# A change to a kernel

A Trainium2 kernel in Tile. Each change is traced through the code before it is run; then its result is given, and at the end why.

## The inputs

From the reference program:

~~~python
D_MODEL = 2048
BATCH = 1
SEQ = 256
DEPTH = 1
HEAD_DIM = 128
N_ATTN_HEADS = 8
ATTN_WIDTH = N_ATTN_HEADS * HEAD_DIM
N_CONV_GROUPS = 8
CONV_CH = N_CONV_GROUPS * HEAD_DIM
MIX_WIDTH = ATTN_WIDTH + CONV_CH
IN_COLS = 3 * ATTN_WIDTH + 2 * CONV_CH
CONV_K = 31
MOBA_BLOCK = 256
MOBA_TOPK = 3
Q_CHUNK = 128
D_FF = -(-8 * D_MODEL // (3 * 256)) * 256
N_MOD = 6
RMS_EPS = 1e-6
LN_EPS = 1e-5
NEG_INF = -1e30
CTX_LEN = 256
GRID_W = 64
N_MIXERS = 3
MIXER_NA = 0
MIXER_GMLP = 1
MIXER_CONV = 2
NA_HEADS = 16
HEAD_DIM_2 = D_MODEL // NA_HEADS
WIN_H = 8
WIN_W = 16
QROWS = 2
GM_WIDTH = 2 * D_MODEL
GM_GROUPS = 16
GM_GROUP_DIM = GM_WIDTH // GM_GROUPS
GM_CHUNK = 128
FFN_DIM = 5504
EPS = 1e-6
_drawn_inputs = setup_inputs
def setup_inputs(seed=0):
    out = dict(first_inputs(seed))
    for name, value in second_inputs(seed + 1).items():
        if name != "x":
            out[name + "_2"] = value
    return out
def setup_inputs(seed=0):
    import zlib
    import numpy as np
    out = dict(_drawn_inputs(seed))
    spreads = {}
    factors = {'mix_pre_g': 8.0,
     'mix_post_g': 8.0,
     'conv_b': 5.942,
     'conv_ln_g': 8.0,
     'conv_ln_b': 8.0,
     'ffn_pre_g': 7.252,
     'ffn_post_g': 8.0,
     'norm_mix_g_2': 8.0,
     'b_ada_2': 3.362,
     'na_q_g_2': 8.0,
     'na_k_g_2': 8.0,
     'na_rpb_2': 8.0,
     'ffn_conv_b_2': 42.974,
     'norm_ffn_g_2': 8.0}
    for name, (base, spread) in spreads.items():
        noise = np.random.default_rng([zlib.crc32(name.encode()), seed]).standard_normal(out[name].shape)
        drawn = base * np.exp(spread * noise) if base else spread * noise
        out[name] = __import__('jax').numpy.asarray(drawn.astype(out[name].dtype))
    for name, factor in factors.items():
        out[name] = (out[name] * factor).astype(out[name].dtype)
    return out
~~~

## The kernel

This version passes the check below. Parts that the changes do not touch are left out, as marked.

~~~python
from collections import deque
from contextlib import ExitStack
import concourse.bass as bass
import concourse.tile as tile
from concourse import mybir
from concourse.masks import make_identity
from concourse._compat import with_exitstack
F32 = mybir.dt.float32
F32R = mybir.dt.float32r
AF = mybir.ActivationFunctionType
ALU = mybir.AluOpType
AX = mybir.AxisListType
PSUM = bass.MemoryType.PSUM
P = 128
D = 2048
KD = D // P
T = 256
# ... lines 18 to 24 stand in the diff
        first = (nk + 1) // 2
        self.halves = [(0, first), (first, nk)] if nk > 1 else [(0, 1)]
class Raw:
    def __init__(self, src, fn, ncols=2048):
        self.src, self.fn, self.nk, self.ncols = src, fn, 2048 // ncols, ncols
        self.early = False
class Call:
    def __init__(self, fn):
        self.fn = fn
class Phase(Call):
    def __init__(self, name, fn):
        self.name, self.fn = name, fn
@with_exitstack
def blocks_kernel(ctx: ExitStack, tc: tile.TileContext, A, out):
    nc = tc.nc
    cpool = ctx.enter_context(tc.tile_pool(name="cpool", bufs=1))
    big = ctx.enter_context(tc.tile_pool(name="big", bufs=1))
    wpool = ctx.enter_context(tc.tile_pool(name="wpool", bufs=1))
    sp = ctx.enter_context(tc.tile_pool(name="sp", bufs=1))
    pmain = ctx.enter_context(tc.tile_pool(name="pmain", bufs=2, space=PSUM))
    dram = ctx.enter_context(tc.tile_pool(name="dram", bufs=1, space=bass.MemoryType.DRAM))
    paux = ctx.enter_context(tc.tile_pool(name="paux", bufs=1, space=PSUM))
    ctx.enter_context(tc.manual_schedule())
    uid = [0]
    def nm(s):
        uid[0] += 1
        return f"{s}_{uid[0]}"
    def bigt(tag, dt=F32, shape=(P, KD, T)):
        return big.tile(list(shape), dt, tag=tag, name=nm(tag))
    def st(tag, shape, bufs=1, dt=F32):
        return sp.tile(list(shape), dt, tag=tag, name=nm(tag), bufs=bufs)
    def aux():
        return paux.tile([P, 512], F32, tag="a", name=nm("a"), bufs=3)
# ... lines 58 to 62 left out
    def act(o, i, f=AF.Copy, scale=1.0, bias=None, **kw):
        if f in (AF.Ln, AF.Exp):
            log_exp_table()
        elif f in (AF.Silu, AF.Sigmoid):
            table[0] = f
        if bias is None:
            nc.scalar.activation(o, i, f, scale=scale, **kw)
        else:
            nc.scalar.activation(o, i, f, bias=bias, scale=scale, **kw)
    tt = nc.vector.tensor_tensor
    ts = nc.vector.tensor_scalar
    stt = nc.vector.scalar_tensor_tensor
    def split(hi, lo, src):
        act(hi, src)
        tt(lo, src, hi.bitcast(F32), ALU.subtract)
    ident = cpool.tile([P, P], F32, tag="ident", name="ident")
    make_identity(nc, ident)
    ones = cpool.tile([P, P], F32, tag="ones", name="ones")
# ... lines 81 to 107 left out
    vec = {}
# ... lines 109 to 121 left out
        [("fcw2", rows(A["ffn_conv_w_2"][0, 2]))],
        [("fcb", rows(A["ffn_conv_b_2"][0]))],
    ]
    rows_t = bigt("mhi", shape=(P, 32, P))
# ... lines 126 to 132 stand in the diff
        ps = aux()
        nc.tensor.transpose(ps[:, :n], rows_t[:n, gi, :], ident[:n, :n])
        col = cpool.tile([P, n], F32, tag=f"vcol{gi}", name=f"vcol{gi}")
        nc.vector.tensor_copy(col, ps[:, :n])
        o = 0
        for name, a in groups[gi]:
            vec[name] = col[:, o:o + a.shape[0]]
            o += a.shape[0]
    load_cols(0)
# ... lines 142 to 151 stand in the diff
    raw_slots = [(wpool.tile([P, 2048], F32, tag=f"raw{i}", name=f"raw{i}"), None) for i in range(RAW_BUFS)]
    def release(it):
        raw_slots.append(it.slot)
    def more_slots(tag):
        t = bigt(tag, shape=(P, 2, 2048))
        return [t[:, 0, :], t[:, 1, :]]
    def run_items():
        raws = deque(it for it in items if not isinstance(it, Call))
        phase = None
        for it in items:
            if isinstance(it, Phase):
                phase = it.name
            it.phase = phase
        seq, nh = deque(), 0
        for it in raws:
            it.raw = None
            if isinstance(it, WTile):
                it.h0 = nh
                it.parts = [None] * len(it.halves)
                for h in range(len(it.halves)):
                    seq.append((it, h))
                    nh += 1
# ... lines 174 to 179 stand in the diff
                it = raws[0]
                usable = [x for x in raw_slots if x[1] in (None, it.phase)]
                if not usable:
                    return
                raws.popleft()
# ... lines 185 to 190 left out
        def splits(upto):
            while state["split"] < upto and seq:
# ... lines 193 to 209 left out
                hv = hi[:, :w].rearrange("p (k c) -> p k c", c=it.ncols)
                lv = lo[:, :w].rearrange("p (k c) -> p k c", c=it.ncols)
# ... lines 212 to 217 left out
        for it in items:
# ... lines 219 to 224 left out
            elif isinstance(it, Raw) and it.early:
                if seq and seq[0][0] is it:
                    seq.popleft()
                    if not it.fn(it.raw):
                        release(it)
                    pump()
            elif isinstance(it, Raw):
                assert it.raw is not None
                if not it.fn(it.raw):
                    release(it)
                pump()
# ... lines 236 to 248 stand in the diff
                        budget -= cost
                        f()
    class Unit:
        def __init__(self, done):
            self.ps, self.done, self.banks = None, done, set()
            self.left = 0
        def tile(self):
            if self.ps is None:
                self.ps = pmain.tile([P, 1024], F32, tag="m", name=nm("m"))
            return self.ps
        def mm(self, c0, w, lhsT, rhs, last):
            ps = self.tile()
            b = c0 // 512
            nc.tensor.matmul(ps[:, c0:c0 + w], lhsT, rhs, start=b not in self.banks,
                             stop=last, skip_group_check=True)
            self.banks.add(b)
# ... lines 265 to 268 left out
    def feat_mms(u, hv, lv, ncols, klist, ktot, xs, cbase, part=None):
# ... lines 270 to 273 left out
        for n, (m, (a, kx, pos)) in enumerate(steps):
            last = pos == ktot - 1
            ws = slice(m * P, (m + 1) * P)
            for xh, xl, off in xs:
                c0 = cbase(m) + off
# ... lines 279 to 283 left out
    def feat_unit(groups, korder, xs, done, part=None):
        u = Unit(done)
        ktot = len(korder)
        tiles = []
        nk = min(2048 // groups[0][2], ktot)
        for kb in range(0, ktot, nk):
            ks = korder[kb:kb + nk]
            for ap, c0, ncols, cbase in groups:
                def mm(it, h, ks=ks, kb=kb, ncols=ncols, cbase=cbase):
                    a, b = it.halves[h]
                    hv, lv = it.parts[h]
                    feat_mms(u, hv, lv, ncols,
                             [(i - a, ks[i][1], kb + i) for i in range(a, b)],
                             ktot, xs(), cbase,
                             part if b + kb == ktot else None)
                    if h == len(it.halves) - 1:
                        u.finish()
                r = ks[0][0]
                assert [k[0] for k in ks] == list(range(r, r + len(ks)))
# ... lines 303 to 313 stand in the diff
                for i in range(a, b):
                    k = kb + i
                    for xh, xl, t, col in xs():
# ... lines 317 to 323 stand in the diff
        u.left = len(tiles)
        return tiles
    full = [(k, k) for k in range(KD)]
    def rsqrt(ps, scale, eps, shape, tag, on_act=False):
        n = shape[1]
        s = st(tag + "s", [P, 512])[:, :n]
        r = st(tag + "r", [P, 512])[:, :n]
        act(s, ps, AF.Ln, scale=scale, bias=eps[:, 0:1])
        act(r, s, AF.Exp, scale=-0.5)
# ... lines 333 to 335 left out
        else:
            ts(ps, ps, scale, eps[:, 0:1], ALU.mult, ALU.add)
            tt(s, r, r, ALU.mult)
        stt(s, s, -0.5, ps, ALU.mult, ALU.mult)
        stt(r, s, 1.5, r, ALU.add, ALU.mult)
        return r
# ... lines 342 to 351 stand in the diff
            v = pt.rearrange("p (b j r) -> p j b r", b=4, j=4)
# ... lines 353 to 358 stand in the diff
            nc.tensor.matmul(ps[32 * j:32 * j + 32, :], c, raw[:, 512 * j:512 * j + 512],
                             start=start, stop=stop)
    def ada_items(ap, chunk, step):
        res = []
        for k in range(KD):
            it = Raw(ap[k * P:(k + 1) * P, chunk * D:(chunk + 1) * D], None)
            it.fn = lambda raw, k=k, it=it: step(it, raw, k)
# ... lines 366 to 390 stand in the diff
        def step(it, raw, k):
            if k == 0:
                box["ps"] = paux.tile([P, 512], F32, tag="ada", name=nm("ada"), bufs=1)
            ada_mms(box["ps"], cols(k), raw, k == 0, k == KD - 1)
# ... lines 395 to 401 stand in the diff
        def f():
            for g in fns:
                g()
# ... lines 405 to 414 stand in the diff
        return vec["b_ada_2"][:, i * KD:(i + 1) * KD]
    def scale_col(name, g, sc):
        t = cpool.tile([P, KD], F32, tag=name, name=name)
        stt(t, sc, 1.0, g, ALU.add, ALU.mult)
        return t
    def prod_col(name, a, b):
        t = cpool.tile([P, KD], F32, tag=name, name=name)
        tt(t, a, b, ALU.mult)
        return t
# ... lines 424 to 449 stand in the diff
    def other_cols():
# ... lines 451 to 461 stand in the diff
            k = k0 + i
            act(hh[:, k, :], src[:, i, :], AF.Identity, scale=a[:, k:k + 1], bias=b[:, k:k + 1])
            ts(tmp[:, i, :], src[:, i, :], a[:, k:k + 1], b[:, k:k + 1], ALU.mult, ALU.add)
        tt(hl[:, k0:k0 + n, :], tmp, hh[:, k0:k0 + n, :].bitcast(F32), ALU.subtract)
# ... lines 466 to 529 stand in the diff
    def conv_tap(n, tap):
        cv, u = box["cv"][:, 0, n, :], box["cv"][:, 1, n, :]
        if tap == 30:
            act(cv, u, AF.Identity, scale=cw(30, n), bias=vec["conv_b"][:, n:n + 1])
        else:
# ... lines 535 to 541 stand in the diff
                nc.tensor.matmul(ps[:, :T], ones, cv[:, i, n, :], start=n == 0, stop=n == 7)
            return ps[:, :T]
        def mean():
            b["mu"] = st("mu", [P, T])
            act(b["mu"], total(0), scale=1.0 / 1024)
        def center(q):
            n = slice(4 * q, 4 * q + 4)
            tt(cv[:, 0, n, :], cv[:, 0, n, :], wide(b["mu"]), ALU.subtract)
            act(cv[:, 1, n, :], cv[:, 0, n, :], AF.Square)
        def var():
            r = rsqrt(total(1), 1.0 / 1024, eps5, [P, T], "h")
            b["r"] = st("mu", [P, T])
            nc.vector.tensor_copy(b["r"], r)
        def finish(q):
            n = slice(2 * q, 2 * q + 2)
            tt(cv[:, 0, n, :], cv[:, 0, n, :], wide(b["r"], 2), ALU.mult)
# ... lines 558 to 588 stand in the diff
                sb = b["s"]
                mx = st("mx", [P, 2], bufs=4)
                b["sm"] = sm = st("sm", [P, 2], bufs=4)
                nc.vector.tensor_reduce(mx[:, 0:1], sb[:, 0:P], AX.X, ALU.max, negate=True)
                nc.vector.tensor_reduce(mx[:, 1:2], sb[:, P:384], AX.X, ALU.max, negate=True)
                act(sb[:, 0:P], sb[:, 0:P], AF.Exp, bias=mx[:, 0:1], accum_out=sm[:, 0:1])
                act(sb[:, P:384], sb[:, P:384], AF.Exp, bias=mx[:, 1:2], accum_out=sm[:, 1:2])
            def n(j=j, b=b):
                sb, sm = b["s"], b["sm"]
                nc.vector.reciprocal(sm, sm)
                ts(sb[:, 0:P], sb[:, 0:P], sm[:, 0:1], None, ALU.mult)
                ts(sb[:, P:384], sb[:, P:384], sm[:, 1:2], None, ALU.mult)
            def t(j=j, b=b):
                ps = aux()
                for i in range(3):
# ... lines 604 to 613 stand in the diff
                                 skip_group_check=True)
                split(mh[:, h, :], ml[:, h, :], ps[:, 0:T])
            heads.append((s, e, n, t, o))
        (s0, e0, n0, t0, o0), (s1, e1, n1, t1, o1) = heads
        return [s0, slot(e0, s1), slot(n0, e1), slot(t0, n1), slot(o0, t1), o1]
    def v1_done(hp):
        def f(ps):
            box["v1"] = qkv[:, 4:6, :]
# ... lines 622 to 641 stand in the diff
            act(box["acc"], src, AF.Square)
            return
        sq = st("k4", [P, 1024], bufs=2)
        act(sq, src, AF.Square)
        acc = box["acc"]
        def add():
            tt(acc, acc, sq, ALU.add)
# ... lines 649 to 654 left out
    def ssq_part(b, src):
        if b == 0:
            flush()
            log_exp_table()
            box["tot"] = aux()
        tot = box["tot"][:, :T]
        sq = st("k4", [P, 1024], bufs=2)[:, :512]
        act(sq, src, AF.Square)
        if b == 0:
            nc.tensor.matmul(tot, ones, box["acc"][:, :T], start=True, stop=False)
        for i in range(2):
# ... lines 666 to 673 stand in the diff
        ps = aux()[:, :T]
        for n in (4, 4, 4, 2, 1, 1):
            gs = slice(k, k + n)
            tt(y[:, gs, :], y[:, gs, :], wide(r, n), ALU.mult)
            tt(box["x"][:, gs, :], box["x"][:, gs, :], y[:, gs, :], ALU.add)
            act(y[:, gs, :], box["x"][:, gs, :], AF.Square)
            for i in range(k, k + n):
                nc.tensor.matmul(ps, ones, y[:, i, :], start=i == 0, stop=i == KD - 1)
            k += n
        return inv_rms(ps)
    def pre_norm(r, hh, hl, a, b):
        y, k = box["y"], 0
        for n in (1, 1, 2, 4, 4, 4):
            gs = slice(k, k + n)
# ... lines 688 to 704 stand in the diff
        return [(box["mh"], box["ml"], 0)]
    def finish_mix():
        while conv_q:
            conv_q.popleft()[1]()
        conv_rate[0] = 0
    def with_gain(y, src, gain, k0, n):
# ... lines 711 to 713 left out
        def f(ps):
            if j == 0:
                box["y"] = bigt("y")
                box["A1"] = prod_col("A1", mod1[:, 2, :], vec["mix_post_g"])
            ssq(j, ps)
            y, a = box["y"], box["A1"]
            bg.append(lambda: with_gain(y, ps, a, 4 * j, 4))
# ... lines 721 to 725 left out
    w_out = A["w_out"][0]
    units = [feat_unit([(w_out, 512 * j, 512, lambda m: m * T)], full, mx,
                       w_out_done(j) if j < 3 else lambda ps: None, w_out_part if j == 3 else None)
             for j in range(4)]
# ... lines 730 to 747 stand in the diff
        box["mh"], box["ml"] = t[:, 0:8, :], t[:, 8:16, :]
    w_gate, w_up, w_down = A["w_gate"][0], A["w_up"][0], A["w_down"][0]
    def up1_done(i, n):
        def f(ps):
            w = n * T
            sg = st("k4", [P, 1024], bufs=2)
            act(sg[:, :w], ps[:, :w], AF.Silu)
            tt(sg[:, :w], sg[:, :w], ps[:, 512:512 + w], ALU.mult)
            mh, ml = box["mh"], box["ml"]
            bg.append(lambda: split(mh[:, i:i + n, :], ml[:, i:i + n, :],
                                    sg[:, :w].rearrange("p (a t) -> p a t", a=n)))
        return f
    def down1_done(j, part):
        def f(ps):
# ... lines 762 to 764 left out
            pv = ps.rearrange("p (a t) -> p a t", a=4)
# ... lines 766 to 776 left out
    def down1_part(ps, b):
        y = box["y"]
        yf = y[:, 12 + 2 * b:14 + 2 * b, :].rearrange("p a t -> p (a t)")
        tt(yf, yf, ps[:, 512 * b:512 * b + 512], ALU.add)
        ssq_part(b, yf)
# ... lines 782 to 791 stand in the diff
        for i in range(0, c1 - c0, 2):
            c = (c0 + i) * P
            work += feat_unit([(w_gate, c, 256, lambda m: m * T),
                               (w_up, c, 256, lambda m: 512 + m * T)], full, hx, up1_done(i, 2))
        if part == 5:
            items += spread(work, side)
            work = []
# ... lines 799 to 808 left out
    def ctx_load(it, raw, i):
        b = {}
        tk = slice(i * P, (i + 1) * P)
# ... lines 812 to 823 left out
        def chunks(q):
            gs = slice(4 * q, 4 * q + 4)
# ... lines 826 to 829 left out
            pv = ps.rearrange("p (a t) -> p a t", a=4)
# ... lines 831 to 833 left out
        def parts(q):
            gs = slice(4 * q, 4 * q + 4)
            split(box["ch"][:, gs, tk], box["cl"][:, gs, tk], b[q])
        rest = ([lambda: chunks(0)]
# ... lines 838 to 845 left out
    extra = []
    for i in range(2):
        it = Raw(A["ctx_2"][0, i * P:(i + 1) * P, :], None)
        it.fn = lambda raw, i=i, it=it: ctx_load(it, raw, i)
# ... lines 850 to 879 left out
    def head_norm(sq, src, gain, dst, order=grid):
        ps = aux()
        nc.tensor.matmul(ps, ones, sq, start=True, stop=True)
# ... lines 883 to 894 left out
        def f(ps):
            flush()
            sq = st("k4", [P, 1024], bufs=2)
            act(sq[:, :512], ps[:, :512], AF.Square)
            bg.append(lambda: head_norm(sq[:, :512], ps[:, :512], gq, qn.rearrange("p a t -> p (a t)"), rev))
            bg.extend(attn2_stages(hp))
        return f
    def attn2_stages(hp):
        b = {}
        out_ = box["o"] if hp < 7 else None
        def s(j, i):
            ps = aux()
            nc.tensor.matmul(ps, qn[:, j, i * P:(i + 1) * P], kn[:, j, :], start=True, stop=True)
            b[j, i] = sb = st("s1", [P, 512], bufs=3)
            e0 = 2 - 2 * i
            tt(sb[:, :T].rearrange("p (e c) -> p e c", e=4), ps[:, :T].rearrange("p (e c) -> p e c", e=4),
               box["bias"][:, j, e0:e0 + 4, :], ALU.add)
            act(sb[:, T:], ps[:, T:])
            if i == 1 and j == 1 and hp < 7:
                load_bias(hp + 1)
        def e(j, i):
            sb = b[j, i]
# ... lines 917 to 930 left out
        def o(j):
            ps = aux()
            for c in range(4):
                nc.tensor.matmul(ps[:, :T], vn[:, c, j * P:(j + 1) * P], b["pt"][:, c, :],
                                 start=c == 0, stop=c == 3)
            h = 2 * hp + j
            if hp < 7:
                act(rev(out_[:, h, :]), grid(ps[:, :T]))
            else:
                split(rev(box["mh"][:, h, :]), rev(box["ml"][:, h, :]), grid(ps[:, :T]))
        blocks = [(0, 0), (0, 1), (1, 0), (1, 1)]
        res = []
# ... lines 943 to 957 left out
    def first_k_unit(c0):
        u = Unit(k2_done)
        tiles = []
        def mm(it, h):
            me = tiles.index(it)
            hv, lv = it.parts[h]
            def go(it, h, xs):
                a, b = it.halves[h]
                hv, lv = it.parts[h]
                k0 = 8 * tiles.index(it)
# ... lines 968 to 979 left out
        for kb in (0, 8):
            tiles.append(WTile(wsrc(w_qkv, kb, 8, c0, 256), 8, 256, mm))
        return list(tiles)
    def start_o():
        box["mh"], box["ml"] = bigt("hhi", F32R), bigt("hlo", F32R)
        for g in range(3):
            gs = slice(4 * g, 4 * g + 4)
            split(box["mh"][:, gs, :], box["ml"][:, gs, :], box["o"][:, gs, :])
# ... lines 988 to 994 stand in the diff
            k_tiles = first_k_unit(2048)
        else:
            k_tiles = feat_unit([(w_qkv, 2048 + c, 256, lambda m: m * 512)], full, lat_ctx, k2_done)
        v_tiles = tok_unit(w_qkv, 4096 + c, 256, lat_ctx_tok, v2_done)
        v_tiles[0].pops = (2, 1)
        q_tiles = feat_unit([(w_qkv, c, 256, lambda m: m * T)], full, hx, q2_done(hp))
# ... lines 1001 to 1016 left out
        def f(ps):
            for m in range(4):
                k = 4 * j + m
                stt(box["x"][:, k, :], ps[:, m * T:(m + 1) * T], mod2[:, 2, k:k + 1], box["x"][:, k, :], ALU.mult, ALU.add)
            ssq(j, box["x"][:, 4 * j:4 * j + 4, :].rearrange("p a t -> p (a t)"))
# ... lines 1022 to 1044 left out
    FC = 43
    def up2_done(c, i, n):
        def f(ps):
            z = st("k4", [P, 1024], bufs=2).rearrange("p (a t) -> p a t", a=4)
            for g in range(2):
                for m in range(n):
                    ch = g * FC + c + m
# ... lines 1052 to 1056 left out
            mh, ml = box["mh"], box["ml"]
# ... lines 1058 to 1073 left out
        def f(ps):
            for m in range(4):
                k = 4 * j + m
                stt(box["x"][:, k, :], ps[:, m * T:(m + 1) * T], mod2[:, 5, k:k + 1], box["x"][:, k, :], ALU.mult, ALU.add)
            if part == 5:
                bg.append(lambda: store_out(4 * j, 4))
# ... lines 1080 to 1085 left out
    for part, (c0, c1) in enumerate([(0, 8), (8, 16), (16, 24), (24, 32), (32, 38), (38, 43)]):
        items.append(Call(lambda: alloc_hidden("hhi")))
        work = []
# ... lines 1089 to 1122 left out
~~~

## The check

Each version is built for the chip and then run in the instruction-level simulator with its race detector on. The run must end, and the outputs must be finite and agree with the reference within bounds. A version can fail by a data race, a semaphore race, a deadlock, NaN or inf, wrong values, a read of memory that it has not written, or a refusal by the build. The simulator fills memory that was never written with NaN and refuses most reads of bytes that still belong to an earlier tile. Tile gives a tile its slot at its first write; tiles of one tag take their slots in the order in which the code first writes them, while other ready work may be reordered; a deadlock over slots is found when the kernel is built.

## Change 1, to the kernel above

~~~diff
--- before.py
+++ after.py
@@ -18,7 +18,17 @@
 SCALE = 128 ** -0.5
 NEG = -1e30
 RAW_BUFS = 4
+CONV_RATE = 5
+MIX_ADA = 14
+LATE_ADA = (0, 0)
+START_ADA = 4
+ADA_WAIT = 6
+HEAD_K = 4
+ENTRY_CHUNKS = (4, 4, 4, 4)
+ENTRY = [(sum(ENTRY_CHUNKS[:i]), n) for i, n in enumerate(ENTRY_CHUNKS)]
+HEAD_ADA = 14
 HALF_BUFS = 4
+ENTRY_AHEAD = 3
 class WTile:
     def __init__(self, src, nk, ncols, mm):
         self.src, self.nk, self.ncols, self.mm, self.pops = src, nk, ncols, mm, (1, 1)
@@ -126,7 +136,7 @@
     for gi, g in enumerate(groups):
         o = 0
         for _, a in g:
-            nc.scalar.dma_start(out=rows_t[o:o + a.shape[0], gi, :], in_=a)
+            (nc.gpsimd if gi else nc.sync).dma_start(out=rows_t[o:o + a.shape[0], gi, :], in_=a)
             o += a.shape[0]
     def load_cols(gi):
         n = sum(a.shape[0] for _, a in groups[gi])
@@ -142,10 +152,12 @@
     cact = cpool.tile([P, 3, KD], F32, tag="cact", name="cact")
     act(cact[:, 0, :], vec["c"], AF.Silu)
     qkv = sp.tile([P, 10, T], F32, tag="qkv", name="qkv")
-    cpair = qkv[:, 6:8, :].rearrange("p a (k i r) -> p (a k) i r", i=2, r=16)
+    sel = cpool.tile([P, 1], F32, tag="sel", name="sel")
+    nc.vector.tensor_reduce(sel, ident[:, 0:P:32], AX.X, ALU.add)
     items = []
     bg = deque()
     conv_q = deque()
+    timers = deque()
     conv_rate = [0]
     def wsrc(ap, k0, nk, c0, ncols):
         return ap[k0 * P:(k0 + nk) * P, c0:c0 + ncols].rearrange("(k p) c -> p k c", p=P)
@@ -174,6 +186,7 @@
             elif it.early:
                 seq.append((it, None))
         free = [False] * nh
+        ahead = {"entry": ENTRY_AHEAD}
         state = {"split": 0}
         def pump():
             while raws:
@@ -236,13 +249,17 @@
             else:
                 for h in range(len(it.halves)):
                     n = it.h0 + h
-                    splits(n + HALF_BUFS)
+                    splits(n + ahead.get(it.phase, HALF_BUFS))
                     done = it.mm(it, h)
                     for j in ([n] if done is None else done):
                         free[j] = True
                     for _ in range(it.pops[h]):
                         if bg:
                             bg.popleft()()
+                    for t in timers:
+                        t[0] -= 1
+                    while timers and timers[0][0] <= 0:
+                        timers.popleft()[1]()
                     budget = conv_rate[0]
                     while conv_q and budget > 0:
                         cost, f = conv_q.popleft()
@@ -303,11 +320,11 @@
                 tiles.append(WTile(wsrc(ap, r, len(ks), c0, ncols), len(ks), ncols, mm))
         u.left = len(tiles)
         return tiles
-    def tok_unit(ap, c0, ncols, xs, done):
+    def tok_unit(ap, c0, ncols, xs, done, k0=0, k1=KD):
         u = Unit(done)
         nk = 2048 // ncols
         tiles = []
-        for kb in range(0, KD, nk):
+        for kb in range(k0, k1, nk):
             def mm(it, h, kb=kb):
                 a, b = it.halves[h]
                 hv, lv = it.parts[h]
@@ -317,7 +334,7 @@
                         tk = slice(t * P, (t + 1) * P)
                         u.mm(col, ncols, xh[:, k, tk], hv[:, i - a, :], False)
                         u.mm(col, ncols, xh[:, k, tk], lv[:, i - a, :], False)
-                        u.mm(col, ncols, xl[:, k, tk], hv[:, i - a, :], k == KD - 1)
+                        u.mm(col, ncols, xl[:, k, tk], hv[:, i - a, :], k == k1 - 1)
                 if h == len(it.halves) - 1:
                     u.finish()
             tiles.append(WTile(wsrc(ap, kb, nk, c0, ncols), nk, ncols, mm))
@@ -342,10 +359,16 @@
     mod1 = cpool.tile([P, 6, KD], F32, tag="mod1", name="mod1")
     mod2 = cpool.tile([P, 6, KD], F32, tag="mod2", name="mod2")
     modc = cpool.tile([P, 2, KD], F32, tag="modc", name="modc")
+    tails = []
     def ada_tail(ps, dests):
+        while tails:
+            tails.pop()()
         sb = st("adasb", [P, 512])
         act(sb, ps)
         def tail():
+            if tail.done:
+                return
+            tail.done = True
             pt = aux()
             for b in range(4):
                 nc.tensor.transpose(pt[:, b * P:(b + 1) * P], sb[:, b * P:(b + 1) * P], ident)
@@ -353,6 +376,8 @@
             for n, dst, bias in dests():
                 tt(dst.rearrange("p (j b) -> p j b", j=4), v[:, :, :, n],
                    bias.rearrange("p (j b) -> p j b", j=4), ALU.add)
+        tail.done = False
+        tails.append(tail)
         bg.insert(0, tail)
     def ada_mms(ps, c, raw, start, stop):
         for j in range(4):
@@ -366,25 +391,30 @@
             it.early = True
             res.append(it)
         return res
-    def ada_vec(ap, chunk, col, dests):
+    def ada_vec(ap, chunk, dests, other=None):
         box = {}
         def step(it, raw, k):
-            c = col(k)[:, 0:1]
             if k == 0:
-                box["it"], box["acc"] = it, raw
-                ts(raw, raw, c, None, ALU.mult)
-                return True
-            acc = box["acc"]
-            for h in range(2):
-                hs = slice(1024 * h, 1024 * h + 1024)
-                stt(acc[:, hs], raw[:, hs], c, acc[:, hs], ALU.mult, ALU.add)
+                settle()
+                box["it"], box["accs"] = it, [raw] + ([other()] if other else [])
+            for n in range(len(dests) - 1, -1, -1):
+                c, acc = dests[n][0](k), box["accs"][n]
+                if k == 0:
+                    ts(acc, raw, c, None, ALU.mult)
+                    continue
+                for h in range(2):
+                    hs = slice(1024 * h, 1024 * h + 1024)
+                    stt(acc[:, hs], raw[:, hs], c, acc[:, hs], ALU.mult, ALU.add)
             if k == KD - 1:
-                def total():
+                def total(n):
                     ps = paux.tile([P, 512], F32, tag="ada", name=nm("ada"), bufs=1)
-                    ada_mms(ps, ones[:, 0:32], acc, True, True)
-                    ada_tail(ps, dests)
-                    release(box["it"])
-                bg.append(total)
+                    ada_mms(ps, ones[:, 0:32], box["accs"][n], True, True)
+                    ada_tail(ps, lambda: [(0, dests[n][1], dests[n][2]())])
+                    if n == 0:
+                        release(box["it"])
+                for n in range(len(dests)):
+                    timers.append([ADA_WAIT + n, lambda n=n: total(n)])
+            return k == 0
         return ada_items(ap, chunk, step)
     def ada_job(ap, chunk, cols, dests):
         box = {}
@@ -395,7 +425,11 @@
             if k == KD - 1:
                 ada_tail(box["ps"], dests)
         return ada_items(ap, chunk, step)
+    def settle():
+        while timers:
+            timers.popleft()[1]()
     def flush():
+        settle()
         while bg:
             bg.popleft()()
     def slot(*fns):
@@ -405,10 +439,8 @@
         return f
     def col1(k):
         return cact[:, 0, k:k + 1].to_broadcast([P, 32])
-    def col2(k):
-        return cact[:, 1, k:k + 1].to_broadcast([P, 32])
-    def col2c(k):
-        return cpair[:, k].rearrange("p a b -> p (a b)")
+    def col(i):
+        return lambda k: cact[:, i, k:k + 1]
     def b1(i):
         return vec["ada_b"][:, i * KD:(i + 1) * KD]
     def b2(i):
@@ -424,26 +456,41 @@
     cols = {}
     ada1 = A["ada_w"][0]
     xT = bigt("x")
-    xs_tok = bigt("y", shape=(P, 2, D))
     xsT = bigt("mlo")
     box = {"x": xT}
+    def wide(r, n=4):
+        return r.unsqueeze(1).to_broadcast([P, n, T])
     def load_x(raw, i):
         sc = pmain.tile([P, 1024], F32, tag="m", name=nm("m"))
+        tk = slice(i * P, (i + 1) * P)
         ss = st("ss", [P, 2], bufs=2)
         for j in range(2):
             act(sc, raw[:, 1024 * j:1024 * j + 1024], AF.Square, accum_out=ss[:, j:j + 1])
+        for q in range(2):
+            ps = pmain.tile([P, 8, P], F32, tag="m", name=nm("m"))
+            for j in range(8):
+                c = q * 8 + j
+                nc.tensor.transpose(ps[:, j, :], raw[:, c * P:(c + 1) * P], ident)
+            o = xT[:, q * 8:q * 8 + 8, tk]
+            if q == 0:
+                nc.vector.tensor_copy(o, ps)
+            else:
+                act(o, ps)
         s1 = st("ss1", [P, 1], bufs=2)
         tt(s1, ss[:, 0:1], ss[:, 1:2], ALU.add)
         r = rsqrt(s1, 1.0 / D, eps6, [P, 1], "h")
-        ts(xs_tok[:, i, :], raw, r, None, ALU.mult)
-        tk = slice(i * P, (i + 1) * P)
-        for src, dst in ((raw, xT), (xs_tok[:, i, :], xsT)):
-            for q in range(2):
-                ps = pmain.tile([P, 8, P], F32, tag="m", name=nm("m"))
-                for j in range(8):
-                    c = q * 8 + j
-                    nc.tensor.transpose(ps[:, j, :], src[:, c * P:(c + 1) * P], ident)
-                act(dst[:, q * 8:q * 8 + 8, tk], ps)
+        diag = box["diag"][:, tk]
+        ts(diag, ident, r, None, ALU.mult)
+    def scale_x():
+        ps = aux()[:, :T]
+        nc.tensor.matmul(ps, ones, box["diag"][:, :T], start=True, stop=True)
+        r = st("mu", [P, T])
+        act(r, ps)
+        for q in range(4):
+            gs = slice(4 * q, 4 * q + 4)
+            tt(xsT[:, gs, :], xT[:, gs, :], wide(r), ALU.mult)
+    box["diag"] = st("pt", [P, 1024])
+    items.append(Phase("start", lambda: more_slots("y") + [qkv[:, 0:8, :].rearrange("p a t -> p (a t)")]))
     for i in range(2):
         items.append(Raw(A["x"][0, i * P:(i + 1) * P, :], lambda raw, i=i: load_x(raw, i)))
     gq = cpool.tile([P, 1], F32, tag="gq", name="gq")
@@ -451,11 +498,9 @@
         for gi in range(1, len(groups)):
             load_cols(gi)
         ts(gq, vec["na_q_g"], SCALE, None, ALU.mult)
+    def second_cols():
         act(cact[:, 1, :], vec["c_2"], AF.Silu)
         act(cact[:, 2, :], vec["c_ctx_2"], AF.Silu)
-        for i in range(2):
-            nc.vector.tensor_copy(cpair[:, :, i, :], cact[:, 1 + i, :].unsqueeze(2).to_broadcast([P, KD, 16]))
-    items.append(Call(other_cols))
     def modulated(src, hh, hl, a, b, k0, n):
         tmp = st("k4", [P, 1024], bufs=2)[:, :n * T].rearrange("p (a t) -> p a t", a=n)
         for i in range(n):
@@ -466,64 +511,105 @@
     def hx():
         return [(box["hh"], box["hl"], 0)]
     w_in = A["w_in"][0]
-    NA = 6
     def start_entry():
         box["hh"], box["hl"] = bigt("hhi", F32R), bigt("hlo", F32R)
         box["a1"] = cpool.tile([P, KD], F32, tag="a1", name="a1")
-        pm = [pmain.tile([P, 1024], F32, tag="m", name=nm("m")) for _ in range(2)]
-        box["ag"] = [pm[i // 2][:, 512 * (i % 2):512 * (i % 2) + 512] for i in range(4)] + [aux(), aux()]
-        box["tr"] = aux()
-        box["ada"] = paux.tile([P, 512], F32, tag="ada", name=nm("ada"), bufs=1)
-    def entry_ada(raw, i, k):
-        for kc in range(KD):
+    def start_acc():
+        box["cv"] = bigt("y", shape=(P, 2, 8, T))
+        box["q1"], box["k1"] = qkv[:, 0:4, :], qkv[:, 4:8, :]
+        box["v1"] = st("acc4", [P, 1024]).rearrange("p (a b) -> p a b", a=2)
+    def entry_ada(raw, g, i, t):
+        k0, n = ENTRY[g]
+        kt = KD // n
+        if t == 0:
+            box["ada", i] = aux()
+        ps = box["ada", i][:, :n * P]
+        for kc in range(kt * t, kt * t + kt):
             j = kc % 4
-            nc.tensor.matmul(box["ada"][32 * j:32 * j + 32, i * P:(i + 1) * P], col1(kc), raw[:, kc, :],
-                             start=kc < 4 and i == 0, stop=kc >= 12, skip_group_check=True)
-        if i == 1:
-            box["sb"] = st("adasb", [P, 512])
-            act(box["sb"][:, :T], box["ada"][:, :T])
-        if i == 0 and k > 0:
-            entry_h(k - 1)
-    def entry_h(k):
-        tr = box["tr"]
-        for i in range(2):
-            nc.tensor.transpose(tr[:, i * P:(i + 1) * P], box["sb"][:, i * P:(i + 1) * P], ident)
-        m2 = st("m2", [P, 2], bufs=2)
-        nc.vector.tensor_reduce(m2, tr[:, :T].rearrange("p (i j r) -> p i j r", i=2, j=4)[:, :, :, 0],
-                                AX.X, ALU.add)
-        tt(mod1[:, 0:2, k], m2, vec["ada_b"][:, 0:2 * KD].rearrange("p (i k) -> p i k", i=2)[:, :, k], ALU.add)
-        stt(box["a1"][:, k:k + 1], mod1[:, 1, k:k + 1], 1.0, vec["mix_pre_g"][:, k:k + 1], ALU.add, ALU.mult)
-        modulated(xsT[:, k:k + 1, :], box["hh"], box["hl"], box["a1"], mod1[:, 0, :], k, 1)
-    def entry_mm(it, h, k):
-        hv, lv = it.parts[h]
-        hh, hl = box["hh"][:, k, :], box["hl"][:, k, :]
-        for p in range(NA):
-            o = box["ag"][p][:, h * T:(h + 1) * T]
-            ws = slice(p * P, (p + 1) * P)
-            for n, (l, r) in enumerate(((hv, hh), (hv, hl), (lv, hh))):
-                nc.tensor.matmul(o, l[:, 0, ws], r, start=k == 0 and h == 0 and n == 0,
-                                 stop=k == KD - 1 and n == 2, skip_group_check=True)
-        if k == KD - 1 and h == 1:
-            box["cv"] = bigt("y", shape=(P, 2, 8, T))
-            conv_rate[0] = 4
-            for p in range(NA):
-                glu(p, box["ag"][p])
-            for g in range(0, NA, 2):
-                conv(range(g, g + 2))
-    def entry_w(k):
-        src = w_in[k * P:(k + 1) * P, 3072:5120].rearrange("p (x c) -> p x c", x=2)[:, :, 0:NA * P]
-        return WTile(src, 2, NA * P, lambda it, h: entry_mm(it, h, k))
-    items.append(Phase("entry", lambda: more_slots("y")))
+            nc.tensor.matmul(ps[32 * j:32 * j + 32, :], col1(kc), raw[:, kc - kt * t, :],
+                             start=kc < 4, stop=kc >= 12, skip_group_check=True)
+        if t == n - 1:
+            box["sb", i] = sb = st("hs" if i else "adasb", [P, 512])
+            act(sb[:, :n * P], ps)
+            if i == 0:
+                bg.append(lambda: entry_h(g))
+    def entry_h(g):
+        k0, n = ENTRY[g]
+        tr = paux.tile([P, 512], F32, tag="ada", name=nm("ada"), bufs=1)[:, :2 * n].rearrange("p (i k) -> p i k", i=2)
+        for i in (1, 0):
+            for k in range(n):
+                nc.tensor.matmul(tr[:, i, k:k + 1], box["sb", i][:, k * P:(k + 1) * P], sel, start=True, stop=True)
+        ks = slice(k0, k0 + n)
+        a = box["a1"]
+        tt(mod1[:, 0:2, ks], tr, vec["ada_b"][:, 0:2 * KD].rearrange("p (i k) -> p i k", i=2)[:, :, ks], ALU.add)
+        stt(a[:, ks], mod1[:, 1, ks], 1.0, vec["mix_pre_g"][:, ks], ALU.add, ALU.mult)
+        for k in range(n):
+            modulated(xsT[:, k0 + k:k0 + k + 1, :], box["hh"], box["hl"], a, mod1[:, 0, :], k0 + k, 1)
+    def acc_done(first, last, dst, then=None, scale=1.0):
+        def f(ps):
+            d = dst()
+            pv = ps.rearrange("p (a b) -> p a b", a=d.shape[1])
+            if first:
+                act(d, pv, scale=scale)
+            elif scale == 1.0:
+                tt(d, d, pv, ALU.add)
+            else:
+                stt(d, pv, scale, d, ALU.mult, ALU.add)
+            if last and then:
+                then()
+        return f
+    def entry_unit(c0, k0, k1, dst, **kw):
+        return feat_unit([(w_in, c0, 512, lambda m: m * T)], [(k, k) for k in range(k0, k1)], hx,
+                         acc_done(k0 == 0, k1 == KD, dst, **kw))
+    def conv_units(k0, k1):
+        res = []
+        for h in range(2):
+            hs = slice(4 * h, 4 * h + 4)
+            res += entry_unit(3072 + 512 * h, k0, k1, lambda hs=hs: box["cv"][:, 1, hs, :])
+            res += entry_unit(4096 + 512 * h, k0, k1, lambda hs=hs: box["cv"][:, 0, hs, :],
+                              then=lambda h=h: glu(h))
+        return res
+    def first_heads():
+        stages = attn1_stages(0) + attn1_stages(1)
+        box["qkfree"] = stages[7]
+        bg.extend(stages)
+    def head_units(k0, k1):
+        res = entry_unit(1024, k0, k1, lambda: box["k1"])
+        res += entry_unit(0, k0, k1, lambda: box["q1"], scale=SCALE)
+        res += tok_unit(w_in, 2048, 512, lambda: [(box["hh"], box["hl"], t, 512 * t) for t in range(2)],
+                        acc_done(k0 == 0, k1 == KD, lambda: box["v1"],
+                                 then=first_heads), k0, k1)
+        return res
+    def spread(work, extra, first=0):
+        res, n = list(work[:first]), 0
+        rest = work[first:]
+        for i, w in enumerate(rest):
+            res.append(w)
+            while n < len(extra) * (i + 1) // len(rest):
+                res.append(extra[n])
+                n += 1
+        return res
+    side = []
+    for ch in (2, 4, 3):
+        side += ada_job(ada1, ch, col1, lambda ch=ch: [(0, mod1[:, ch, :], b1(ch))])
     items.append(Call(start_entry))
-    for k in range(KD + 1):
-        if k < KD:
-            for i in range(2):
-                items.append(Raw(wsrc(ada1, 0, KD, i * D + k * P, P),
-                                 lambda raw, i=i, k=k: entry_ada(raw, i, k), P))
-        else:
-            items.append(Call(lambda: entry_h(KD - 1)))
-        if k > 0:
-            items.append(entry_w(k - 1))
+    adas = [[Raw(wsrc(ada1, t * (KD // n), KD // n, i * D + k0 * P, n * P),
+                 lambda raw, g=g, i=i, t=t: entry_ada(raw, g, i, t), n * P)
+             for i in (1, 0) for t in range(n)] for g, (k0, n) in enumerate(ENTRY)]
+    items += adas[0][:START_ADA] + [Call(scale_x)] + adas[0][START_ADA:]
+    items += [Call(flush), Call(other_cols), Phase("entry", lambda: more_slots("mhi")), Call(start_acc)]
+    for g, (k0, n) in enumerate(ENTRY):
+        w = conv_units(k0, k0 + n)
+        if k0 < HEAD_K:
+            w += head_units(k0, k0 + n)
+        nxt = adas[g + 1] if g + 1 < len(ENTRY) else []
+        for i, t in enumerate(w):
+            m = -(-len(nxt) // (len(w) - i))
+            items += nxt[:m]
+            nxt = nxt[m:]
+            items.append(t)
+        if k0 + n == KD:
+            items += spread(head_units(HEAD_K, KD), side[:HEAD_ADA])
     def cw(tap, n):
         t, o = ("conv_w0", tap) if tap < 16 else ("conv_w1", tap - 16)
         return vec[t][:, o * 8 + n:o * 8 + n + 1]
@@ -535,7 +621,7 @@
             d = 30 - tap
             stt(cv[:, d:], u[:, :T - d], cw(tap, n), cv[:, d:], ALU.mult, ALU.add)
     def ln_stages():
-        cv, mh, ml, b = box["cv"], box["mh"], box["ml"], {}
+        cv, b = box["cv"], {}
         def total(i):
             ps = aux()
             for n in range(8):
@@ -558,31 +644,34 @@
             for i in (2 * q, 2 * q + 1):
                 act(cv[:, 1, i, :], cv[:, 0, i, :], AF.Silu, scale=vec["conv_ln_g"][:, i:i + 1],
                     bias=vec["conv_ln_b"][:, i:i + 1])
-            split(mh[:, 8 + 2 * q:10 + 2 * q, :], ml[:, 8 + 2 * q:10 + 2 * q, :], cv[:, 1, n, :])
+            m = slice(8 + 2 * q, 10 + 2 * q)
+            split(box["mh"][:, m, :], box["ml"][:, m, :], cv[:, 1, n, :])
         return [mean, lambda: center(0), lambda: center(1), var] + [lambda q=q: finish(q) for q in range(4)]
-    def glu(n, ps):
-        sg = st("k4", [P, 1024], bufs=2)[:, :T]
-        act(sg, ps[:, T:2 * T], AF.Sigmoid)
-        tt(box["cv"][:, 1, n, :], ps[:, :T], sg, ALU.mult)
+    def glu(h):
+        n = slice(4 * h, 4 * h + 4)
+        cv = box["cv"]
+        def start_conv():
+            conv_rate[0] = CONV_RATE
+            conv(range(4 * h, 4 * h + 4))
+            if h == 1:
+                conv_q.extend((4, f) for f in ln_stages())
+        bg.append(lambda: act(cv[:, 0, n, :], cv[:, 0, n, :], AF.Sigmoid))
+        bg.append(lambda: tt(cv[:, 1, n, :], cv[:, 1, n, :], cv[:, 0, n, :], ALU.mult))
+        bg.append(start_conv)
     def conv(chunks):
         for tap in [30] + list(range(30)):
             for n in chunks:
                 conv_q.append((1, lambda n=n, tap=tap: conv_tap(n, tap)))
-    def ag_done(ps):
-        for i in range(2):
-            glu(NA + i, ps[:, 512 * i:512 * i + 512])
-        conv(range(NA, 8))
-        conv_q.extend((4, f) for f in ln_stages())
     def attn1_stages(hp):
         q, k, v = box["q1"], box["k1"], box["v1"]
-        mh, ml = box["mh"], box["ml"]
         heads = []
         for j in range(2):
             b = {}
-            def s(j=j, b=b):
+            i = 2 * hp + j if hp < 2 else j
+            def s(i=i, b=b):
                 ps = aux()
-                nc.tensor.matmul(ps[:, 0:P], q[:, j, 0:P], k[:, j, 0:P], start=True, stop=True)
-                nc.tensor.matmul(ps[:, P:3 * P], q[:, j, P:T], k[:, j, :], start=True, stop=True)
+                nc.tensor.matmul(ps[:, 0:P], q[:, i, 0:P], k[:, i, 0:P], start=True, stop=True)
+                nc.tensor.matmul(ps[:, P:3 * P], q[:, i, P:T], k[:, i, :], start=True, stop=True)
                 b["s"] = sb = st("s1", [P, 512], bufs=3)[:, :384]
                 tt(sb, ps[:, :384], cmask.rearrange("p a b -> p (a b)"), ALU.add)
             def e(j=j, b=b):
@@ -604,10 +693,11 @@
                     nc.tensor.transpose(ps[:, i * P:(i + 1) * P], b["s"][:, i * P:(i + 1) * P], ident)
                 b["pt"] = pt = st("pt", [P, 1024])
                 act(pt[:, :384], ps[:, :384])
-            def o(j=j, b=b):
+            def o(j=j, i=i, b=b):
                 ps = aux()
+                mh, ml = box["mh"], box["ml"]
                 h = 2 * hp + j
-                vs = slice(j * P, (j + 1) * P)
+                vs = slice(i * P, (i + 1) * P)
                 nc.tensor.matmul(ps[:, 0:T], v[:, 0, vs], b["pt"][:, 0:T], start=True, stop=False,
                                  skip_group_check=True)
                 nc.tensor.matmul(ps[:, P:T], v[:, 1, vs], b["pt"][:, T:T + P], start=False, stop=True,
@@ -622,20 +712,14 @@
             act(box["v1"], ps[:, :512].rearrange("p (a t) -> p a t", a=2))
             bg.extend(attn1_stages(hp))
         return f
-    def qk1_done(ps):
-        flush()
-        box["q1"], box["k1"] = qkv[:, 0:2, :], qkv[:, 2:4, :]
-        act(box["q1"], ps[:, :512].rearrange("p (a t) -> p a t", a=2), scale=SCALE)
-        act(box["k1"], ps[:, 512:].rearrange("p (a t) -> p a t", a=2))
-    def spread(work, extra, first=0):
-        res, n = list(work[:first]), 0
-        rest = work[first:]
-        for i, w in enumerate(rest):
-            res.append(w)
-            while n < len(extra) * (i + 1) // len(rest):
-                res.append(extra[n])
-                n += 1
-        return res
+    def qk1_done(hp):
+        def f(ps):
+            while box["qkfree"] in bg or (hp == 3 and bg):
+                bg.popleft()()
+            box["q1"], box["k1"] = qkv[:, 0:2, :], qkv[:, 2:4, :]
+            act(box["q1"], ps[:, :512].rearrange("p (a t) -> p a t", a=2), scale=SCALE)
+            act(box["k1"], ps[:, 512:].rearrange("p (a t) -> p a t", a=2))
+        return f
     def ssq(j, src):
         if j == 0:
             box["acc"] = st("acc4", [P, 1024])
@@ -666,8 +750,6 @@
             nc.tensor.matmul(tot, ones, sq[:, i * T:(i + 1) * T], start=False, stop=b == 1 and i == 1)
     def inv_rms(ps):
         return rsqrt(ps, 1.0 / D, eps6, [P, T], "h")
-    def wide(r, n=4):
-        return r.unsqueeze(1).to_broadcast([P, n, T])
     def post_norm():
         r = inv_rms(box["tot"][:, :T])
         y, k = box["y"], 0
@@ -688,17 +770,15 @@
             tt(y[:, gs, :], box["x"][:, gs, :], wide(r, n), ALU.mult)
             modulated(y[:, gs, :], hh, hl, a, b, k, n)
             k += n
-    work = []
-    work += feat_unit([(w_in, 3072 + NA * P, 256, lambda m: 512 * m),
-                       (w_in, 4096 + NA * P, 256, lambda m: 512 * m + T)], full, hx, ag_done)
     def alloc_mix():
         box["mh"], box["ml"] = bigt("mhi", F32R), bigt("mlo", F32R)
+    work = []
     items.append(Phase("mix", lambda: []))
     items.append(Call(alloc_mix))
-    for hp in range(4):
+    for hp in range(2, 4):
         c = 256 * hp
         work += feat_unit([(w_in, c, 256, lambda m: m * T),
-                           (w_in, 1024 + c, 256, lambda m: 512 + m * T)], full, hx, qk1_done)
+                           (w_in, 1024 + c, 256, lambda m: 512 + m * T)], full, hx, qk1_done(hp))
         work += tok_unit(w_in, 2048 + c, 256,
                          lambda: [(box["hh"], box["hl"], t, t * T) for t in range(2)], v1_done(hp))
     def mx():
@@ -730,18 +810,23 @@
     u0, u1 = units[0], units[1]
     u0[0].pops = u1[0].pops = (2, 2)
     work += [u0[0], u1[0], Call(flush), u0[1], u1[1], Call(finish_mix)] + u0[2:] + u1[2:] + units[2] + units[3]
-    side = []
-    side += ada_job(ada1, 2, col1, lambda: [(0, mod1[:, 2, :], b1(2))])
-    side += ada_job(ada1, 4, col1, lambda: [(0, mod1[:, 4, :], b1(4))])
-    side += ada_job(ada1, 3, col1, lambda: [(0, mod1[:, 3, :], b1(3))])
-    items += spread(work, side)
-    def to_ffn1():
-        r = post_norm()
+    n = HEAD_ADA + MIX_ADA
+    items += spread(work[:12], side[HEAD_ADA:n])
+    items.append(Phase("w_out", lambda: more_slots("hhi") + more_slots("hlo")))
+    items += spread(work[12:], side[n:len(side) - sum(LATE_ADA)])
+    def ffn1_post():
+        box["r"] = post_norm()
+        flush()
+    def ffn1_pre():
         flush()
         a = scale_col("a2", vec["ffn_pre_g"], mod1[:, 4, :])
         box["hh"], box["hl"] = bigt("hhi", F32R), bigt("hlo", F32R)
-        pre_norm(r, box["hh"], box["hl"], a, mod1[:, 3, :])
-    items.append(Call(to_ffn1))
+        pre_norm(box["r"], box["hh"], box["hl"], a, mod1[:, 3, :])
+    late = side[len(side) - sum(LATE_ADA):]
+    for it in late:
+        it.early = False
+    items += late[:LATE_ADA[0]] + [Call(ffn1_post)] + late[LATE_ADA[0]:] + [Call(ffn1_pre)]
+    items.append(Call(second_cols))
     items.append(Phase("ffn1", lambda: more_slots("mlo")))
     def alloc_hidden(tag):
         t = bigt(tag, F32R)
@@ -782,10 +867,12 @@
         if b == 1:
             with_gain(y, y[:, 12:16, :].rearrange("p a t -> p (a t)"), box["A2"], 12, 4)
     ada2 = A["w_ada_2"][0]
-    side = ada_vec(ada1, 5, col1, lambda: [(0, mod1[:, 5, :], b1(5))])
+    acc_ctx = lambda: qkv[:, 0:8, :].rearrange("p a t -> p (a t)")
+    side = ada_vec(ada1, 5, [(col(0), mod1[:, 5, :], lambda: b1(5))])
     for ch in (0, 1):
-        side += ada_job(ada2, ch, col2c, lambda ch=ch: [(0, mod2[:, ch, :], b2(ch)), (16, modc[:, ch, :], b2(ch))])
-    side += ada_vec(ada2, 5, col2, lambda: [(0, mod2[:, 5, :], b2(5))])
+        side += ada_vec(ada2, ch, [(col(1), mod2[:, ch, :], lambda ch=ch: b2(ch)),
+                                   (col(2), modc[:, ch, :], lambda ch=ch: b2(ch))], acc_ctx)
+    side += ada_vec(ada2, 5, [(col(1), mod2[:, 5, :], lambda: b2(5))])
     work = []
     for part, (c0, c1) in enumerate([(0, 6), (6, 12), (12, 20), (20, 28), (28, 36), (36, 44)]):
         work.append(Call(lambda: alloc_hidden("mhi")))
@@ -988,7 +1075,7 @@
         bg.append(lambda: split(box["mh"][:, 12:14, :], box["ml"][:, 12:14, :], box["o"][:, 12:14, :]))
     side = deque()
     for ch in (2, 4, 3):
-        side.extend(ada_vec(ada2, ch, col2, lambda ch=ch: [(0, mod2[:, ch, :], b2(ch))]))
+        side.extend(ada_vec(ada2, ch, [(col(1), mod2[:, ch, :], lambda ch=ch: b2(ch))]))
     for hp in range(8):
         c = 256 * hp
         if hp == 0:
~~~

### Trace

1. Hunks in order.
- Constants; `WTile` itself is unchanged.
- Row DMAs move from scalar to sync/gpsimd.
- `cpair` goes; `sel` [P,1] and the `timers` deque come.
- Split-ahead is 3 in phase "entry", and timers tick once per half.
- `tok_unit` takes `k0,k1`.
- `ada_tail` gains `tails`; `ada_vec` handles several accumulators (one in `qkv[:, 0:8]`) and timers; `settle` joins `flush`.
- `load_x` and `scale_x` replace `xs_tok`, using tags "pt", "mu" and "a".
- Entry is rebuilt: ada chunks of 512 columns in "a" banks, `sel` matmuls in "ada", and accumulators in "y", `qkv` and "acc4".
- `glu` goes over SBUF. Attention for heads 0-3 uses 4-head tensors. `qk1_done` drains by `qkfree`.
- Phases "start", "entry" (mhi), "w_out" (hhi, hlo); `to_ffn1` is split; `second_cols` moves.

2. Raw slots in "start". The slots are 4 + 2 from `more_slots("y")` + 1 view of `qkv` (8×256 = 2048 floats). Could these bytes be reused while a raw still needs them? Ten raws carry the phase (2 of x, 8 of `adas[0]`). All are consumed before `Call(start_acc)`, and `usable` admits only `None` or the item's own phase. `cv` on "y" and `q1,k1` in `qkv` are first written by `acc_done` after that. No later raw can land there.

3. Is `mhi` free at Phase "entry"? `rows_t` is read by `load_cols(0)` and by `other_cols`, and `Call(other_cols)` stands just before the Phase. Its slots are used by entry items only, and `alloc_mix` follows all of them.

4. `Call(flush)` runs `entry_h(0)` before `other_cols`, and it needs `vec["ada_b"]` and `vec["mix_pre_g"]`. These must be in `groups[0]`; those lines are left out. `c` (16 rows), `ada_b` (96) and `mix_pre_g` (16) would make exactly 128 rows. Open, though nothing printed contradicts it.

5. x scaling. `diag = ident * r` for each 128-token half fills `box["diag"][:, :T]`. `matmul(ps, ones, diag)` gives out[m,t] = r[t] in every partition, so `xT * wide(r)` is the normalised x. Both halves are written by the two x raws, ahead of `scale_x`. "pt" is not allocated again until attention.

6. Entry ada. With n=4, kt=4, at t=0 kc is 0..3, one start per quadrant j (zero region: bank × quadrant). Trips t=1,2 add, and t=3 (kc 12..15) stops. Is `sel` right? `ident[:, 0:P:32]` summed gives 1 at partitions 0, 32, 64, 96, so `sb.T @ sel` adds the four quadrant sums once each. Each `tr` column is written with start=True. The Trainium skill's PSUM page states that only bits are cleared by this, not data, and nothing accumulates afterwards, so earlier columns in the bank survive.

7. PSUM banks: pmain 2×2, "a" 3, "ada" 1, total 8. Can the single "ada" deadlock between `entry_h` and `ada_job`? Group 2 has 4 tiles and 8 ada raws, 2 before each tile, so `entry_h(3)` enters `bg` before the last tile and is popped after its first half. `side` raws come after group 3's conv tiles, and a lookahead of 3 halves does not reach back into group 2. The order is safe. An "a" bank is held across four ada items, but only one at a time, leaving two.

8. Does h exist before use? Group 0: `flush`. For group 1, group 0's 7 tiles (4 conv + 3 head) take 8 raws as 2,1,1,1,1,1,1; `entry_h(1)` is popped in the seventh. "hs" and "adasb" are overwritten for group 2 only after that.

9. Accumulation. `entry_unit` over 4 k: nk=4, one tile, 4 m's × 256 = 1024 columns. `d.shape[1]` is 4 for cv, q1 and k1, 2 for v1. First writes are `act` at k0=0; later parts are `tt` or `stt` with one PSUM input, legal for VectorE. `head_units(4,16)` gives 3 tiles per unit, first=False, last=True. `tok_unit` stops at k=15 and puts t=0,1 in separate banks. Scale is applied to every q1 part, so the sum is scaled once.

10. Gate: `cv[:,0]` holds columns 4096+, sigmoid in place, then `cv[:,1] *= cv[:,0]`, then `start_conv`. Tap 30 overwrites `cv[:,0]` only from `conv_q`, later in order. Can `finish` touch `box["mh"]` before `alloc_mix`? 248 taps at 5 per half over about 18 head halves is 90 plus a few; the `finish` stages are queued behind all 248. Not reached.

11. Do the first heads' `o` stages run before `alloc_mix`? `first_heads` fires in the last entry tile; one pop follows, and stage 4 is the first `o`. It is not reached either, and `mh` is now looked up inside `o`.

12. q/k reuse. `qk1_done(2)` overwrites `qkv[:,0:4]`. `stages[7]` is slot(e0,s1) of hp=1, the last reader of q and k, and the loop pops until it is gone. v1 for those heads is in "acc4", so `v1_done(2)` writing `qkv[:,4:6]` harms nothing. `qk1_done(3)` empties `bg`. "acc4" is reallocated by `ssq(0)` afterwards.

13. `work[:12]`: two hp × (4 + 2 tiles) = 12. `hhi`/`hlo` become raw slots after the last reader of `hx`. `side[28:48]` fits inside the phase, since LATE_ADA is zero, and `ffn1_pre` reallocates once all are consumed. mod1 row 2 finishes in mix and is flushed before `u0[1]`, hence before "A1".

14. `ada_vec`: at k=0 n=1 first writes `qkv` from raw, then n=0 scales raw in place; the reverse would have been wrong. `settle()` at k=0 reads the previous `qkv` sum before it is overwritten. `total(1)` needs "adasb": `tails.pop()()` runs the earlier transposes first. A total left after the last side raws of ffn1 is run by `flush` in `ctx_start`. `second_cols` precedes "ffn1", whose first 16 early raws use `col(0)`, so lookahead cannot meet an unwritten `cact[:,1]`. Whether left-out ffn1 lines use `qkv` cannot be seen.

15. Weighing. No race, deadlock or stale read follows from the printed lines. The riskiest new access is the reuse of `qkv` as raw slot, q/k, and accumulator. It is closed by `while box["qkfree"] in bg or (hp == 3 and bg)` together with `settle()`. What remains is the left-out `groups[0]` and ffn1 lines. The forecast is that the version passes.

Verdict before the run: it passes the check (chance of passing: 77 in 100).

### Result

The version passed the check.

## Why change 1 passed

A near version deadlocked:

~~~text
DeadlockException: Deadlock detected!
Tile adasb_728_8383 (needed by I-8384, InstActivation from kernel.py::79) is waiting for a slot of tag 'adasb' of pool 'sp' (bufs=1); all of that tag's slots are held by adasb_726_8375.
If the tiles on a line above must be live at the same time, raise bufs= for their tag or give some of them another tag.
  line 1197, in kernel: with tile.TileContext(nc) as tc:
~~~

From that version to this one (the hunks that bear on the fault; 7 others are left out):

~~~diff
--- before.py
+++ after.py
@@ -360,8 +360,14 @@
     mod2 = cpool.tile([P, 6, KD], F32, tag="mod2", name="mod2")
     modc = cpool.tile([P, 2, KD], F32, tag="modc", name="modc")
+    tails = []
     def ada_tail(ps, dests):
+        while tails:
+            tails.pop()()
         sb = st("adasb", [P, 512])
         act(sb, ps)
         def tail():
+            if tail.done:
+                return
+            tail.done = True
             pt = aux()
             for b in range(4):
@@ -371,4 +377,6 @@
                 tt(dst.rearrange("p (j b) -> p j b", j=4), v[:, :, :, n],
                    bias.rearrange("p (j b) -> p j b", j=4), ALU.add)
+        tail.done = False
+        tails.append(tail)
         bg.insert(0, tail)
     def ada_mms(ps, c, raw, start, stop):
@@ -388,6 +396,5 @@
         def step(it, raw, k):
             if k == 0:
-                while timers:
-                    timers.popleft()[1]()
+                settle()
                 box["it"], box["accs"] = it, [raw] + ([other()] if other else [])
             for n in range(len(dests) - 1, -1, -1):
@@ -419,7 +426,9 @@
                 ada_tail(box["ps"], dests)
         return ada_items(ap, chunk, step)
-    def flush():
+    def settle():
         while timers:
             timers.popleft()[1]()
+    def flush():
+        settle()
         while bg:
             bg.popleft()()
~~~

The tightest spot is `sb = st("adasb", [P, 512])`: the tag has one slot, and its readers, four transposes, sit in a deferred `tail` placed by `bg.insert(0, tail)`.

A two-destination `ada_vec` leaves two totals in `timers`. When timers expire on successive halves, each half pops at least one `bg` entry under the printed `pops`, so the first tail runs between them. In the near version the timer loops in `step` at `k == 0` and in `flush()` (now `settle()`) run whatever totals are left with no pop between them. The second `act(sb, ps)` is then issued ahead of the transposes that would free the slot.

The near version's message fits that. `adasb_726` holds the slot that `adasb_728` waits for, with one name, 727, between them. An intervening `total` takes one name for its "ada" tile, whereas a tail run between them would also have named an "a" tile. The waiting instruction is an activation, as `act(sb, ps)` is. Which job and which call drained the timers is not printed; the next `step` at `k == 0` or a `flush` is likely.

Here `while tails: tails.pop()()` issues the pending transposes before the new `adasb` write, and `tail.done` makes the later `bg` entry a no-op. The deciding rule, one slot held until its readers have finished, fits the message and code.

On a chip. No chip run of this version is shown, and a pass in the simulator leaves that open.

The trace in hindsight. Step 14 decided it: `total(1)` needs "adasb", and `tails.pop()()` runs the earlier transposes first, which is exactly what the near version lacked. Step 15 instead ranked the reuse of `qkv` as riskiest; those closures hold too.



The recounted figures stand: 7 tiles and 8 raws in group 0, 8 PSUM banks, 248 taps against 90 in 18 halves, `stages[7]` as the last q/k reader, and `side[28:48]`.

Step 4 guessed the rows of `groups[0]`. The pass settles that `ada_b` and `mix_pre_g` exist when `entry_h(0)` runs, not the exact 128-row grouping. Step 14's unseen use of `qkv` in ffn1 caused no failure in the simulator.

To carry over. When a one-slot tile's readers are deferred in a queue, check every path that can run two producers without draining the queue between them, such as a settle or flush loop, and find the line that issues the old readers before the new write.
